# A change to a kernel

A Trainium2 kernel in raw Bass. Each change is traced through the code before it is run; then its result is given, and at the end why.

## The inputs

From the reference program:

~~~python
D_MODEL = 1024
BATCH = 1
SEQ = 512
DEPTH = 2
N_A = DEPTH // 2
N_B = DEPTH - N_A
PLE_DIM = 256
N_HEADS = 16
HEAD_DIM = 64
ROPE_DIM = 32
QK_DIM = HEAD_DIM + ROPE_DIM
Q_LORA = 384
KV_LORA = 256
MIX_WIDTH = N_HEADS * HEAD_DIM
MLA_IN = Q_LORA + KV_LORA + ROPE_DIM + MIX_WIDTH
SB_IN = 2 * MIX_WIDTH
ROPE_THETA = 10000.0
Q_BLOCK = 128
EPS = 1e-6
N_A_LAYERS = DEPTH // 2
N_B_LAYERS = DEPTH - N_A_LAYERS
CHUNK = 128
A_EXPAND = 2
A_WIDTH = A_EXPAND * D_MODEL
A_GROUPS = 16
A_GROUP_DIM = A_WIDTH // A_GROUPS
N_Q_HEADS = D_MODEL // HEAD_DIM
N_KV_HEADS = max(1, N_Q_HEADS // 8)
Q_PER_KV = N_Q_HEADS // N_KV_HEADS
B_WIDTH = N_Q_HEADS * HEAD_DIM
KV_WIDTH = N_KV_HEADS * HEAD_DIM
WINDOW = 128
EPS_2 = 1e-5
_drawn_inputs = setup_inputs
def setup_inputs(seed=0):
    out = dict(first_inputs(seed))
    for name, value in second_inputs(seed + 1).items():
        if name != "x":
            out[name + "_2"] = value
    return out
def setup_inputs(seed=0):
    import zlib
    import numpy as np
    out = dict(_drawn_inputs(seed))
    spreads = {}
    factors = {'mla_ln_g': 8.0,
     'mla_q_norm_g': 8.0,
     'mla_kv_norm_g': 8.0,
     'mla_q_head_g': 8.0,
     'mla_k_head_g': 8.0,
     'kv_ln_g': 8.0,
     'sb_ln_g': 8.0,
     'a_norm_g_2': 8.0,
     'a_ln_g_2': 31.36,
     'a_ln_b_2': 28.855,
     'a_bs_2': 8.0,
     'kv_norm_g_2': 23.258,
     'b_kv_2': 19.404,
     'b_norm_g_2': 21.512,
     'b_bq_2': 8.0,
     'b_sinks_2': 182.264,
     'final_norm_g_2': 20.359}
    for name, (base, spread) in spreads.items():
        noise = np.random.default_rng([zlib.crc32(name.encode()), seed]).standard_normal(out[name].shape)
        drawn = base * np.exp(spread * noise) if base else spread * noise
        out[name] = __import__('jax').numpy.asarray(drawn.astype(out[name].dtype))
    for name, factor in factors.items():
        out[name] = (out[name] * factor).astype(out[name].dtype)
    return out
~~~

## The kernel

This version passes the check below. Parts that the changes do not touch are left out, as marked.

~~~python
import numpy as np
from contextlib import ExitStack
import concourse.bass as bass
from concourse import mybir
F32 = mybir.dt.float32
F32R = mybir.dt.float32r
I32 = mybir.dt.int32
ALU = mybir.AluOpType
ACT = mybir.ActivationFunctionType
AX = mybir.AxisListType
P = 128
T = 512
MB = T // P
D = 1024
KD = D // P
HEADS = 16
PAIRS = HEADS // 2
HD = 64
ROPE = 32
QK = HD + ROPE
# ... lines 21 to 28 left out
KEY_COL = [0, 512, 896, 1152]
QRY_BANK = [(2, 0), (2, 128), (1, 0), (0, 0)]
QRY_COL = [0, 128, 384, 768]
TRI = 1280
PIECES = [([(1, 512, 384), (2, 896, 384)], 512, TRI), ([(0, 0, 512)], 0, 512)]
def constants():
# ... lines 35 to 37 left out
    inv_swa = (np.float32(10000.0) ** (-np.arange(0, HD, 2, dtype=np.float32) / np.float32(HD))).astype(np.float32)
    ang = (np.arange(T, dtype=np.float32)[:, None] * inv_swa[None, :]).astype(np.float32)
    cos, sin = np.cos(ang), np.sin(ang)
    cos2 = np.concatenate([cos, cos], 1).reshape(MB, P, HD).transpose(1, 0, 2).reshape(P, MB * HD)
    sin2 = np.concatenate([-sin, sin], 1).reshape(MB, P, HD).transpose(1, 0, 2).reshape(P, MB * HD)
# ... lines 43 to 54 left out
    at, cols = 0, {}
    for name, a in parts.items():
        cols[name] = (at, at + a.shape[1])
        at += a.shape[1]
# ... lines 59 to 65 left out
class Chain:
# ... lines 67 to 78 left out
    def end(self, count):
        assert self.n - self.n0 == self.per, (self.n - self.n0, self.per)
# ... lines 81 to 85 left out
def build(nc, ctx, ins, out, cols):
    sems = {}
    def S(name):
        if name not in sems:
            sems[name] = ctx.enter_context(nc.semaphore(name))
        return sems[name]
    base = 16512
    at = [base]
    ctx.enter_context(nc.sbuf_tensor("arena", [P, (nc.sbuf_usable_end - base) // 4 - 64], F32))
    def keep(name, shape, dt=F32):
        n = int(np.prod(shape[1:])) * 4
        t = nc.alloc_sbuf_tensor_at(name, shape, dt, offset=at[0])
        at[0] += (n + 31) // 32 * 32
        return t
# ... lines 100 to 107 stand in the diff
    SGM = at[0]
    sgm = [keep(f"sgm{s}", [P, T]) for s in range(2)]
    sq = [keep(f"sq{s}", [P, T]) for s in range(2)]
    acc = keep("acc", [P, T])
    rstd = keep("rstd", [P, T])
    ncst = cols["inv_mla"][1]
    cst = keep("cst", [P, ncst])
    ident, keep_t, inv_mla = (cst[:, slice(*cols[n])] for n in ("ident", "keep_t", "inv_mla"))
    ident_r = keep("ident_r", [P, P], F32R)
    neg_tri_r = keep("neg_tri_r", [P, P], F32R)
    neg_one_r = keep("neg_one_r", [P, P], F32R)
    causal_r = keep("causal_r", [P, P], F32R)
    strict_r = keep("strict_r", [P, P], F32R)
    window_r = keep("window_r", [P, 2 * P], F32R)
    ones = keep("ones", [P, P])
    gains_row = keep("gains_row", [64, P])
    gains = keep("gains", [P, 64])
    pos_i = keep("pos_i", [MB, P], I32)
    pos_f = keep("pos_f", [MB, P])
    pos = keep("pos", [P, MB])
    small = keep("small", [P, 640])
    assert at[0] % 32 == 0
    R2 = at[0]
    def put(name, shape, kb, dt=F32, of=None):
        off = (R2 if of is None else of) + int(kb * 1024)
        assert of is not None or off + int(np.prod(shape[1:])) * 4 <= nc.sbuf_usable_end, name
        return nc.alloc_sbuf_tensor_at(name, shape, dt, offset=off)
    ps = [nc.alloc_psum_tensor(f"ps{b}", [P, T], F32) for b in range(8)]
    a1h, a1l = put("a1h", [P, KD, T], 0, F32R), put("a1l", [P, KD, T], 16, F32R)
    x_tok = put("x_tok", [P, MB, D], 32)
    nmask = cols["window"][1] - cols["neg_tri"][0]
    masks = put("masks", [P, nmask], 12)
    p_tok = put("p_tok", [P, MB, PLE], 0, of=SGM)
    pTh, pTl = put("pTh", [P, 2, T], 52, F32R), put("pTl", [P, 2, T], 56, F32R)
    pe_out = put("pe_out", [P, KD, T], 32)
    cqh, cql = put("cqh", [P, 5, T], 0, F32R), put("cql", [P, 5, T], 10, F32R)
    q_tok = put("q_tok", [P, MB, HEADS * QK], 20)
# ... lines 145 to 156 stand in the diff
    head_g = put("head_g", [P, 2, QK], 76)
    rope_b = [put(f"rope_b{s}", [P, MB, ROPE], 84.5 + 0.5 * s) for s in range(2)]
    kT_sh = put("kT_sh", [P, KD, T], 32)
    v_sh = put("v_sh", [P, MB, D], 48)
    qT_sb = put("qT_sb", [P, KD, T], 64)
    k_both = [put(f"k_both{s}", [P, T], 12 + 2 * s, F32R) for s in range(2)]
    q_both = [put(f"q_both{s}", [P, T], 28 + 2 * s, F32R) for s in range(2)]
    q_low = put("q_low", [P, T], 26, F32R)
    KQ = k_both, q_both, q_low
    k_both0 = [put(f"k_both0{s}", [P, T], 2 * s, F32R, of=SGM) for s in range(2)]
    q_both0 = [put(f"q_both0{s}", [P, T], 4 + 2 * s, F32R, of=SGM) for s in range(2)]
    q_low0 = put("q_low0", [P, T], 8, F32R, of=SGM)
    KQ0 = k_both0, q_both0, q_low0
    def head_rows(s, other=False):
        return slice(HD * (s ^ other), HD * (s ^ other) + HD)
    v_pair2 = put("v_pair2", [P, MB, P], 10)
    sp = [put(f"sp{s}", [P, TRI], 5 * s) for s in range(2)]
    sp_h, sp_l = put("sp_h", [P, TRI], 16, F32R), put("sp_l", [P, TRI], 21, F32R)
    a_T = [put("a_T0", [P, TRI], 80), put("a_T1", [P, TRI], 4, of=SGM)]
# ... lines 176 to 180 left out
    v_ring = [put(f"v_ring{s}", [P, MB, P], 80 + 2 * s) for s in range(2)] + [put(f"v_ring{2 + s}", [P, MB, P], 2 * s, of=SGM) for s in range(2)]
    ln_g, ln_b = put("ln_g", [P, GW], 0, of=SG), put("ln_b", [P, GW], 8, of=SG)
# ... lines 183 to 185 left out
    k_dup = put("k_dup", [P, MB, 2, 2 * HD], 4)
# ... lines 187 to 193 left out
    bkv_all, bq_all = put("bkv_all", [P, KVW], 82), put("bq_all", [P, D], 0, of=SGM)
    cos2, sin2 = put("cos2", [P, MB, HD], 83), put("sin2", [P, MB, HD], 84)
    sink = put("sink", [P, HEADS], 85)
# ... lines 197 to 209 left out
    q_ss, k_ss = little(HEADS, MB), little(HEADS, MB)
# ... lines 211 to 216 left out
    minus_half = little(HEADS * MB)
    ang, turns = little(MB, 16), little(MB, 16)
    assert sm[0] <= 640, sm[0]
    sin_t = keep("sin_t", [P, MB, 16])
    cos_t = keep("cos_t", [P, MB, 16])
# ... lines 222 to 227 left out
    for name, n in (("h_mla", 8), ("latent", 5), ("o_mla", 8), ("p0", 2), ("x0", 8), ("h_kv", 8), ("h_sb", 8), ("o_sb", 8),
# ... lines 229 to 245 left out
    LINEARS = [
        Linear("mla_cq", w_in, 8, columns(0, 672, 336), True, A0, items("h_mla")),
        Linear("mla_gate", w_in, 8, columns(672, 1696), False, A0, items("h_mla")),
        Linear("q_up", ins["mla_w_q_up"][0], 3, columns(0, HEADS * QK, 4 * QK), True, CQ[:3], IQ),
        Linear("kv_up", ins["mla_w_kv_up"][0], 2, columns(0, 2048), True, CQ[3:], IL),
        Linear("out0", ins["mla_w_out"][0], 8, columns(0, D), False, A0, items("o_mla")),
# ... lines 252 to 267 left out
        Linear("b_out", ins["b_w_out_2"][0], 8, columns(0, D), False, A0, items("o_b")),
    ]
    lin, loads, n_groups = {}, [], 0
    read_by = {"out0": ("src_ready", source(first_item["x0"]) - 1), "out1": ("src_ready", source(first_item["x1"]) - 1),
               "g_out": ("x_new", 24), "b_out": ("x_new", 32),
               "gate1": ("g_read", 0), "g_v": ("g_read", 8), "g_u": ("g_read", 24), "g_g": ("g_read", 40)}
    group_read = []
    for L in LINEARS:
        lin[L.name] = L
        L.load0, L.group0 = len(loads), n_groups
        L.read, L.read0 = read_by.get(L.name, (L.name + "_read", 0))
        for g, (c0, w) in enumerate(L.groups):
            group_read.append((L.read, L.read0 + 4 * (g + 1)))
            for k0 in range(0, L.kt, 2):
# ... lines 282 to 287 stand in the diff
        return 4 * (lin["q_up"].group0 % 2) + k % 4
    def end_load(name):
        return lin[name].load0 + lin[name].lpg * lin[name].n
    loaded = [S(f"loaded{s}") for s in range(4)]
    block = ctx.enter_context(nc.Block())
    GAIN = {"h_mla": 0, "h_kv": 8, "h_sb": 16, "h_g": 24, "h_bkv": 32, "h_bq": 40, "final": 48, "latent": 56, "q": 61, "k": 62}
    def gain(name, k=0, rows=P):
        c = GAIN[name] + k
        return gains[0:rows, c:c + 1]
    def parts(s):
        for name, bufs in (("h_mla", A0), ("latent", CQ), ("o_mla", A0), ("p0", PT_), ("x0", A1), ("h_kv", A0), ("h_sb", A1), ("o_sb", A0),
                           ("p1", PT_), ("x1", A1), ("h_g", A0), ("y", Y), ("h_bkv", A1), ("h_bq", A0), ("o_b", A0)):
            k = s - first_item[name]
            if 0 <= k < len(bufs):
# ... lines 302 to 304 left out
    def _(sp_):
# ... lines 306 to 308 left out
        def load(r, i=None):
# ... lines 310 to 314 left out
            src = src[:, :, c0:c0 + w] if i is None else src[:, :, bass.ds(i * (2 * T) + c0, w)]
            sp_.dma_start(stage[r % 4][:, 0:nk, 0:w], src).then_inc(loaded[r % 4], 16)
        for L in LINEARS:
            if L.name in LOOPED:
                with sp_.Fori(0, L.n // 2) as i:
                    for r in range(L.load0, L.load0 + 2 * L.lpg):
                        load(r, i)
            else:
                for r in range(L.load0, end_load(L.name)):
# ... lines 324 to 332 left out
    def _(pe):
# ... lines 334 to 337 left out
        def group(L, g, i=None, before={}):
            G = L.group0 + g
            for l, last in ((0, "o_read"), (1, "o2_read")):
                if G == lin[f"out{l}"].group0 + 1:
                    pe.wait_ge(S(last), HEADS)
                    pe.wait_ge(S("src_ready"), source(first_item[f"p{l}"] + 1))
            if G == lin["out1"].group0 + 1:
                pe.wait_ge(S("ws_ok"), 4)
            if G == lin["b_out"].group0 + 1:
                pe.wait_ge(S("ow_read"), HEADS)
            if G == lin["g_g"].group0 + 1:
# ... lines 349 to 355 left out
            def products(k, n):
                r = L.load0 + g * L.lpg + k // 2
                wh, wl, (ah, al) = w_hi[r % 2], w_lo[r % 2], L.acts[k]
                sl = slice(n * P, (n + 1) * P)
# ... lines 360 to 362 left out
            for k in range(L.kt):
                r = L.load0 + g * L.lpg + k // 2
# ... lines 365 to 379 left out
        def linear(name, r=None, before={}, late={}):
            L = lin[name]
# ... lines 382 to 388 left out
        norm_bank = {lin[name].group0 + 1: r + 1 for r, name in enumerate(("mla_cq", "sh_k", "g_v", "b_q"))}
# ... lines 390 to 420 left out
        def latents(first, last):
            def do():
                G = lin["q_up"].group0
# ... lines 424 to 434 left out
        def to_T(s, ring, sem, bank=7):
# ... lines 436 to 442 left out
        def mla_k(h, s):
            pe.wait_ge(S("qT_ok"), h + 1)
            to_T(s, k_ring, "kT_done")
        def mla_scores(h, s, first):
            pe.wait_ge(S("kT_ok"), h + 1)
            if not first:
                pe.wait_ge(S("exp_done"), MB * h)
            for j in reversed(range(MB)):
                b, c = QRY_BANK[j]
                n = (j + 1) * P
                pe.matmul(ps[b][:, c:c + n], qT[s][0:QK, j * P:(j + 1) * P], kT[s][0:QK, 0:n],
                          start=j != 0, stop=False, skip_group_check=True)
                pe.matmul(ps[b][:, c + j * P:c + n], ident_r[:, :], causal_r[:, :], start=False, stop=True, skip_group_check=True)\
# ... lines 456 to 462 stand in the diff
                for j in range(q + 1):
                    b, c = KEY_BANK[j]
                    t = pe.transpose(ps[3 + b][:, c + (q - j) * P:c + (q - j + 1) * P],
# ... lines 466 to 479 stand in the diff
            mla_scores(a, 0, first)
            if first:
                pe.wait_ge(S(group_read[G + 3][0]), group_read[G + 3][1])
            mla_q(b, 1)
            if not first:
                mla_values(a - 1, i - 1, False)
            mla_k(b, 1)
            mla_probs_T(a, first)
            mla_scores(b, 1, False)
            if not last:
                mla_q(a + 2, 0)
            mla_values(a, i, first)
            if not last:
                mla_k(a + 2, 0)
            mla_probs_T(b, False)
        G = lin["kv_up"].group0
        assert G % 2 == 0
# ... lines 497 to 507 left out
        def on_the_way(l):
            assert lin[f"out{l}"].group0 % 2 == 0
            def extra_inputs():
                pe.wait_ge(S("p_in"), 16 * (l + 1))
                for k in range(2):
                    for m in range(MB):
                        t = pe.transpose(ps[4 + k][:, m * P:(m + 1) * P], p_tok[:, m, k * P:(k + 1) * P], ident)
                    t.then_inc(S("p_T"), 1)
            def spatial_weights():
                pe.wait_ge(S("o2_read"), HEADS)
                pe.wait_ge(S("src_ready"), source(first_item["p1"] + 1))
                pe.wait_ge(S("ws_in"), 16)
                for g in range(GROUPS):
                    t = pe.transpose(ps[4 + g // 4][:, (g % 4) * P:(g % 4 + 1) * P], ws_tok[:, g, :], ident)
                    if g % 4 == 3:
                        t.then_inc(S("ws_T"), 1)
# ... lines 524 to 530 stand in the diff
        linear("sh_k", 1)
        linear("sh_v")
        linear("sb_gate")
        def sb_scores(s, kq):
            kb, qb, ql = kq[0][s], kq[1][s], kq[2]
            for j in reversed(range(MB)):
                b, c = KEY_BANK[j]
                n = T - j * P
                bank = ps[3 * s + b]
                kk, qq = slice(j * P, (j + 1) * P), slice(j * P, T)
                pe.matmul(bank[:, c:c + n], kb[:, kk], qb[:, qq], start=j != 2, stop=False, skip_group_check=True)
                pe.matmul(bank[:, c:c + n], kb[head_rows(s), kk], ql[head_rows(s), qq], start=False, stop=False, skip_group_check=True)
                t = pe.matmul(bank[:, c:c + P], ident_r[:, :], strict_r[:, :], start=False, stop=False, skip_group_check=True)
                if j < 2:
                    t.then_inc(S("z_done"), 1)
        def sb_tails(h, s):
            for j in reversed(range(MB)):
# ... lines 548 to 550 left out
                for k in range(j, MB):
# ... lines 552 to 554 left out
                    pe.matmul(to, w[:, :], sp_h[:, KEY_COL[k]:KEY_COL[k] + n], start=False, stop=False, skip_group_check=True)
                    t = pe.matmul(to, w[:, :], sp_l[:, KEY_COL[k]:KEY_COL[k] + n], start=False, stop=k == MB - 1, skip_group_check=True)
            t.then_inc(S("tail_done"), 1)
        def sb_values(h, s, pair):
            pe.wait_ge(S("a_done"), h + 1)
            pe.wait_ge(S("v2_ok"), pair + 1)
            if not (isinstance(h, int) and h < 2):
                pe.wait_ge(S("o2_read"), h - 1)
            for j in range(MB):
                t = pe.matmul(ps[6 + s][:, j * P:T], v_pair2[:, j, :], a_T[s][:, KEY_COL[j]:KEY_COL[j] + T - j * P],
                              start=j == 0, stop=j == MB - 1, skip_group_check=True)
            t.then_inc(S("o2_done"), 1)
        def sb_step(h, s, pair, scores=True):
            sb_tails(h, s)
            sb_values(h - 1, 1 - s, pair if s else pair - 1)
# ... lines 570 to 574 left out
        G = lin["sb_q"].group0
        assert G % 2 == 0
# ... lines 577 to 600 left out
        for s in range(2):
            sb_step(HEADS - 2 + s, s, PAIRS - 1, scores=False)
        sb_values(HEADS - 1, 1, PAIRS - 1)
# ... lines 604 to 608 left out
        assert lin["g_g"].group0 % 2 == 0
        with pe.Fori(0, GROUPS // 4) as i:
            for s in range(4):
# ... lines 612 to 615 left out
                for c in range(MB):
                    t = pe.matmul(ps[4 + s][:, c * P:(c + 1) * P], v_ring[s][:, c, :], wsT[:, bass.ds(g, 1), :],
                                  start=c == 0, stop=c == MB - 1, skip_group_check=True)
# ... lines 619 to 623 left out
        G = lin["b_gate"].group0
        assert G % 2 == 1
# ... lines 626 to 637 left out
        def win_scores(h, s, e):
            rows = slice(HD * s, HD * s + HD)
            for n in range(MB):
                bank, c = ps[W_SCORES[s] + n // 2], (n % 2) * 256
                q = bqT[rows, n * P:(n + 1) * P]
                if n == 0:
                    pe.matmul(bank[:, P:2 * P], q, k2T[rows, e, 0:P], start=True, stop=False, skip_group_check=True)
                    pe.matmul(bank[:, P:2 * P], ident_r[:, :], window_r[:, P:2 * P], start=False, stop=True, skip_group_check=True)
                else:
                    pe.matmul(bank[:, c:c + 256], q, k2T[rows, e, (n - 1) * P:(n + 1) * P], start=n == 2, stop=False, skip_group_check=True)
                    t = pe.matmul(bank[:, c:c + 256], ident_r[:, :], window_r[:, :], start=False, stop=True, skip_group_check=True)
# ... lines 649 to 656 left out
        def win_values(h, s, e, first=False):
# ... lines 658 to 660 left out
            for j in range(MB):
                n = min(256, T - j * P)
                t = pe.matmul(ps[W_OUT][:, j * P:j * P + n], v_dup[:, e, j, :], pwT[s][:, j, 0:n],
                              start=j == 0, stop=j == MB - 1, skip_group_check=True)
            t.then_inc(S("ow_done"), 1)
        def win_q(i, bank=W_Q):
            pe.wait_ge(S("bq_ok"), i + 1)
            if not (isinstance(i, int) and i == 0):
# ... lines 669 to 672 left out
        def win_step(h, s, i, before, after, q=True):
# ... lines 674 to 680 left out
            if before is not None:
                win_values(h - 1, 1 - s, before, first=isinstance(h, int) and h == 1)
# ... lines 683 to 699 left out
        pe.wait_ge(S("wexp_done"), HEADS)
        linear("b_out", before={1: lambda: win_values(HEADS - 1, 1, 1)})
        for k in range(KD):
            pe.wait_ge(S("fin_ready"), k + 1)
            if k % 4 == 0:
                G = lin["b_out"].group0 + k // 4
                pe.wait_ge(S(group_read[G][0]), group_read[G][1])
            if k == 5:
                for n, (sem, count, t) in enumerate((("acc_done", 7 * 4 + 6, acc), ("sq_done", 8 * 4 + 8, sq[1]))):
                    pe.wait_ge(S(sem), count)
                    for m in range(MB):
                        last = pe.matmul(result_bank(3, 1)[:, T - MB + m:T - MB + m + 1], t[:, m * P:(m + 1) * P], ones[:, 0:1],
                                         start=n == m == 0, stop=n == 1, skip_group_check=True)
# ... lines 713 to 718 left out
    def _(act):
# ... lines 720 to 725 left out
        def split(r, i=None):
# ... lines 727 to 733 left out
            act.activation(w_hi[r % 2][:, 0:nk, 0:w], stage[r % 4][:, 0:nk, 0:w], ACT.Copy).then_inc(S("hi_ready"), 1)
        def hi(s):
# ... lines 736 to 740 left out
            else:
                act.wait_ge(S("src_ready"), source(s))
                act.activation(h, src, ACT.Copy).then_inc(S("act_hi"), 1)
        def used(name):
            act.wait_ge(S("ring_used"), end_load(name))
        def group_done(L, g, i=None):
            act.wait_ge(S("ring_used"), L.load0 + (g + 1) * L.lpg + (0 if i is None else i * 2 * L.lpg))
        def linear(name, read=None, extra=(), first=None, further=False, near=False):
            L, extra = lin[name], list(extra)
            def reads(g, banks, i=None):
                if read:
                    if L.load0 + (g + 1) * L.lpg < len(loads):
# ... lines 753 to 755 left out
            def groups(count, i=None):
                for g in range(count):
                    for j in range(L.lpg):
                        split_to(L.load0 + g * L.lpg + j + 1, i)
# ... lines 760 to 763 left out
                end = L.load0 + count * L.lpg
# ... lines 765 to 771 left out
            if name in LOOPED:
                n = 3 if further else 1 if near else 2
                split_to(L.load0 + n - 1)
                assert ahead[0] == L.load0 + n
                with act.Fori(0, L.n // 2) as i:
                    ahead[0] = L.load0 + n
# ... lines 778 to 781 left out
            assert not extra
# ... lines 783 to 787 left out
        def chunk(t, k):
            return t[:, k, :] if isinstance(k, int) else t[:, bass.ds(k, 1), :]
# ... lines 790 to 793 left out
        def copy_to(t):
            def read(L, g, n, bank):
                act.activation(chunk(t, 4 * g + n), bank[:, :], ACT.Copy).then_inc(S(L.read), 1)
# ... lines 797 to 814 left out
        def the_masks():
            act.wait_ge(S("masks_in"), 16)
            m0 = cols["neg_tri"][0]
            for t, name in ((neg_tri_r, "neg_tri"), (causal_r, "causal"), (strict_r, "strict_t"), (window_r, "window")):
                a, b = cols[name]
                act.activation(t[:, :], masks[:, a - m0:b - m0], ACT.Copy).then_inc(S("masks_ok"), 1)
            act.wait_ge(S("cst_in"), 16)
            act.activation(ident_r[:, :], ident, ACT.Copy).then_inc(S("masks_ok"), 1)
# ... lines 823 to 852 left out
        def kv_read(L, g, n, bank):
            act.activation(kv_tok[:, n, 4 * g:4 * g + 4, :], bank[:, :].rearrange("p (h d) -> p h d", h=4), ACT.Identity,
# ... lines 855 to 857 left out
        def k_squares(g):
            act.wait_ge(S("kv_up_read"), MB * (g + 1))
            squares(kv_tok[:, :, 4 * g:4 * g + 4, 0:HD], 4 * HD, lin["q_up"].n + g)
        act.wait_ge(S("kr_ok"), 1)
        linear("q_up", q_read)
        def head_T(h, s, sem, to, g, ok, bank=7):
            act.wait_ge(S(sem), h + 1)
            if not (isinstance(h, int) and h < 2):
# ... lines 866 to 871 left out
        def probs(h, s, first=False, between=None):
            if not first:
                act.wait_ge(S("pT_done"), h)
            for r, j in enumerate(reversed(range(MB))):
                if r == (1 if first else 2) and between:
                    between()
                act.wait_ge(S("nb_done"), MB * h + (r + 1 if j > 1 else MB))
                b, c = QRY_BANK[j]
                n = (j + 1) * P
                scale = q_ss[:, h, j:j + 1] if isinstance(h, int) else q_ss[:, bass.ds(h, 1), j]
                act.activation(pr[:, QRY_COL[j]:QRY_COL[j] + n], ps[b][:, c:c + n], ACT.Exp, bias=nb[:, j:j + 1],
                               scale=scale, accum_out=ssum[:, j:j + 1]).then_inc(S("exp_done"), 1)
        def probs_T(h, first=False):
# ... lines 885 to 891 stand in the diff
        def mla_pair(i, first=False, last=False):
            a, b = 2 * i, 2 * i + 1
            probs(a, 0, first, lambda: head_T(b, 1, "qT_done", qT, "q", "qT_ok"))
            head_T(b, 1, "kT_done", kT, "k", "kT_ok")
# ... lines 896 to 902 stand in the diff
                k_squares(lin["kv_up"].n - 1)
            if not first:
                o_hi(i - 1, a0h, "o_read", "o_mla")
            probs(b, 1, between=None if last else lambda: head_T(a + 2, 0, "qT_done", qT, "q", "qT_ok"))
            if not last:
                head_T(a + 2, 0, "kT_done", kT, "k", "kT_ok")
            probs_T(b)
        mla_pair(0, first=True)
# ... lines 911 to 916 stand in the diff
            for s in items(f"p{l}", 0, 2):
                hi(s)
        def x_hi(l):
            def read(L, g, n, bank):
                hi(first_item[f"x{l}"] + 4 * g + n)
            return read
        def sigmoid(l, r, after):
            def read(L, g, n, bank):
                k = 4 * g + n
                if k >= 2:
                    act.wait_ge(S("x_new"), 8 * r + k - 1)
                act.activation(sgm[k % 2][:, :], bank[:, :], ACT.Sigmoid).then_inc(S(L.read), 1)
                if k:
# ... lines 930 to 947 left out
        def soft(h, s, first=False):
            done = []
            for p, (parts_, a, b) in enumerate(PIECES):
# ... lines 951 to 955 left out
                done.append(link.mark(t))
            for p, (_, a, b) in enumerate(PIECES):
                link.wait(done[p])
                done[p] = link.mark(act.activation(sp[s][:, a:b], sp[s][:, a:b], ACT.Exp, scale=-1.0))
            for p, (_, a, b) in enumerate(PIECES):
                link.wait(done[p])
                act.activation(sp[s][:, a:b], sp[s][:, a:b], ACT.Ln, bias=1.0).then_inc(S("soft_done"), 1)
        def weights(h, s, first=False):
# ... lines 964 to 966 left out
            for b, (c, n) in enumerate(((0, T), (T, 384), (896, 384))):
                t = act.activation(a_T[s][:, c:c + n], ps[3 * s + b][:, 0:n], ACT.Exp)
            t.then_inc(S("a_done"), 1)
        def sb_values(i, first=False):
            if not first:
                act.wait_ge(S("o2_done"), 2 * i)
            vs = v_sh[:, :, i * P:(i + 1) * P] if isinstance(i, int) else v_sh[:, :, bass.ds(i * P, P)]
            act.activation(v_pair2[:, :, :], vs, ACT.Copy).then_inc(S("v2_ok"), 1)
        def q_twice(pair, s, kq):
            q = qT_sb[head_rows(s), pair, :] if isinstance(pair, int) else qT_sb[head_rows(s), bass.ds(pair, 1), :]
            act.activation(kq[1][s][head_rows(s, True), :], q, ACT.Copy).then_inc(S("q_twice"), 1)
# ... lines 978 to 1020 left out
        def g_silu(L, g, n, bank):
# ... lines 1022 to 1026 left out
            for m in (n - 1, n):
                act.wait_ge(S("src_ready"), 4 * g + (m + source(first_item["y"])))
                act.activation(chunk(yh, 4 * g + m), tmp[m % 2][:, :], ACT.Copy).then_inc(S("act_hi"), 1)
# ... lines 1030 to 1032 left out
        with act.Fori(0, GROUPS // 4) as i:
            for s in range(4):
                g = 4 * i + s
                act.wait_ge(S("sv_free"), g + 1)
                act.activation(v_ring[s][:, :, :], v_g[:, bass.ds(g, 1), :, :], ACT.Copy).then_inc(S("vr_ok"), 1)
        act.preload_act_table_set("silu_and_others")
        linear("g_g", g_silu, further=True)
        def x_square(r, after=None):
# ... lines 1041 to 1051 left out
        def win_q(i, first=False, bank=W_Q):
# ... lines 1053 to 1055 left out
            act.activation(bqT[:, :], ps[bank][:, :], ACT.Copy, scale=HD ** -0.5).then_inc(S("bqT_ok"), 1)
        def win_probs(h, s):
            act.wait_ge(S("wnb_done"), h + 1)
            if not (isinstance(h, int) and h < 2):
# ... lines 1060 to 1066 left out
        def win_probs_T(h, s):
            act.wait_ge(S("wT_done"), h + 1)
            if not (isinstance(h, int) and h < 2):
                act.wait_ge(S("ow_done"), h - 1)
            flat = pwT[s][:, :, :].rearrange("p j c -> p (j c)")
            act.activation(flat[:, 0:T], ps[W_PROBS][:, :], ACT.Copy)
            act.activation(flat[:, T:T + 384], ps[W_PROBS + 1][:, 0:384], ACT.Copy).then_inc(S("pwT_ok"), 1)
# ... lines 1074 to 1084 left out
        def keys_and_q():
            for e in range(2):
                act.wait_ge(S("k2_T"), e + 1)
                act.activation(k2T[:, e, :], ps[W_SCORES[1] + e][:, :], ACT.Copy).then_inc(S("k2_ok"), 1)
# ... lines 1089 to 1096 left out
        split_to(lin["b_out"].load0 + 1)
# ... lines 1098 to 1106 left out
    def _(dve):
# ... lines 1108 to 1113 left out
        def split(r, i=None):
# ... lines 1115 to 1118 left out
            dve.tensor_tensor(w_lo[r % 2][:, 0:nk, 0:w], stage[r % 4][:, 0:nk, 0:w], w_hi[r % 2][:, 0:nk, 0:w], ALU.subtract)\
               .then_inc(S("lo_ready"), 1)
        def lo(s):
# ... lines 1122 to 1124 left out
            if name in ROUND:
                dve.scalar_tensor_tensor(l, xT[:, k, :], gain(name, k), h, ALU.mult, ALU.subtract).then_inc(S("act_lo"), 1)
            else:
                dve.tensor_tensor(l, src, h, ALU.subtract).then_inc(S("act_lo"), 1)
# ... lines 1129 to 1131 left out
        def group_done(L, g, i=None):
            dve.wait_ge(S("ring_used"), L.load0 + (g + 1) * L.lpg + (0 if i is None else i * 2 * L.lpg))
        def linear(name, read=None, extra=(), then=None, first=None, further=False, near=False):
            L, extra = lin[name], list(extra)
            def reads(g, banks, i=None):
                if read:
                    if L.load0 + (g + 1) * L.lpg < len(loads):
                        group_done(L, g, i)
                    at = g if i is None else g + 2 * i
                    for n in banks:
                        read(L, at, n, ps[4 * ((L.group0 + g) % 2) + n])
                        if then and n % 2:
                            then(at, n - 1)
            def groups(count, i=None):
                for g in range(count):
                    for j in range(L.lpg):
                        split_to(L.load0 + g * L.lpg + j + 1, i)
# ... lines 1149 to 1152 left out
                end = L.load0 + count * L.lpg
# ... lines 1154 to 1160 left out
            if name in LOOPED:
                n = 3 if further else 1 if near else 2
                split_to(L.load0 + n - 1)
                assert ahead[0] == L.load0 + n
                with dve.Fori(0, L.n // 2) as i:
                    ahead[0] = L.load0 + n
# ... lines 1167 to 1170 left out
            assert not extra
        def chunk(t, k):
            return t[:, k, :] if isinstance(k, int) else t[:, bass.ds(k, 1), :]
# ... lines 1174 to 1184 left out
        def norm(r, eps, name):
            def do():
                bank = ps[4 * ((lin[name].group0 + 1) % 2) + 3]
# ... lines 1188 to 1196 left out
        def normed_to(t, r, scale=None):
            def read(L, g, n, bank):
                dve.wait_ge(S("rstd_ok"), r + 1)
                k = 4 * g + n
                to = t[n % 2][:, :] if isinstance(t, list) else chunk(t, k)
                if isinstance(t, list):
# ... lines 1203 to 1251 left out
        def tables():
            dve.wait_ge(S("sin_ok"), 2)
            dve.wait_ge(S("head_in"), 32)
            for w in range(2):
                lo_g = head_g[:, w:w + 1, HD:HD + 16].to_broadcast([P, MB, 16])
                hi_g = head_g[:, w:w + 1, HD + 16:QK].to_broadcast([P, MB, 16])
# ... lines 1258 to 1286 left out
        def head_sums(ss, n, name, later=()):
            def read(L, g, m, bank):
                if m < MB - 1 or g in later:
                    return
                step = g + (0 if name == "q" else lin["q_up"].n) + 1
# ... lines 1292 to 1303 left out
        G = lin["kv_up"].n - 1
        linear("kv_up", head_sums(k_ss, 4 * HD, "k", (G,)), near=True)
        dve.wait_ge(S("q_ss_ok"), 4)
        def maxima(h):
            def scaled(j, n):
                link.wait(n)
                scale = q_ss[:, h, j:j + 1] if isinstance(h, int) else q_ss[:, bass.ds(h, 1), j]
                dve.scalar_tensor_tensor(nb[:, j:j + 1], mx[:, j:j + 1], -1.0, scale, ALU.mult, ALU.mult).then_inc(S("nb_done"), 1)
            last = None
            for r, j in enumerate(reversed(range(MB))):
                b, c = QRY_BANK[j]
                dve.wait_ge(S("s_done"), MB * h + (r + 1 if j > 1 else MB))
                n = link.mark(dve.tensor_reduce(mx[:, j:j + 1], ps[b][:, c:c + (j + 1) * P], AX.X, ALU.max))
                if last:
                    scaled(*last)
                last = (j, n)
            scaled(*last)
        def normalize(h):
            for r, j in enumerate(reversed(range(MB))):
                dve.wait_ge(S("exp_done"), MB * h + (r + 1))
                link(dve.reciprocal(rsum[:, j:j + 1], ssum[:, j:j + 1]))
# ... lines 1325 to 1335 stand in the diff
            rows = slice(HD * s, HD * s + HD)
            g = sg[rows, pair, :] if isinstance(pair, int) else sg[rows, bass.ds(pair, 1), :]
            dve.tensor_tensor(tmp[0][rows, :], bank[rows, :], g, ALU.mult).then_inc(S(read), 1)
        def o_lo(pair, h, l, name):
            dve.wait_ge(S("act_hi"), pair + (first_item[name] + 1))
            dve.tensor_tensor(chunk(l, pair), tmp[0][:, :], chunk(h, pair), ALU.subtract).then_inc(S("act_lo"), 1)
        def mla_pair(i, first=False):
            a, b = 2 * i, 2 * i + 1
            maxima(a)
            normalize(a)
            if not first:
                o_gate(a - 1, 1, i - 1, ps[6], "o_done", "o_read", "o_mla")
            probs_T(a, first)
            maxima(b)
            if first:
                head_sums(k_ss, 4 * HD, "k")(lin["kv_up"], G, MB - 1, None)
            if not first:
                o_lo(i - 1, a0h, a0l, "o_mla")
            normalize(b)
            o_gate(a, 0, i, ps[6], "o_done", "o_read", "o_mla")
            probs_T(b)
        dve.wait_ge(S("sg_ready"), 8)
        mla_pair(0, first=True)
        with dve.Fori(1, PAIRS - 1) as i:
            link.begin(i, 1, 16)
# ... lines 1361 to 1368 stand in the diff
                s = first_item[f"p{l}"] + k
                dve.wait_ge(S("p_T"), 2 * l + k + 1)
                tmp_free(f"p{l}", k)
                dve.tensor_copy(tmp[s % 2][:, :], ps[4 + k][:, :]).then_inc(S("src_ready"), 1)
            return make
        def add_out(l):
            def read(L, g, n, bank):
                k = 4 * g + n
                dve.tensor_tensor(xT[:, k, :], xT[:, k, :], bank[:, :], ALU.add).then_inc(S("src_ready"), 1)
                if 0 < k < 4:
                    lo(first_item[f"x{l}"] + k - 1)
            return read
        def add_gated(r, after):
# ... lines 1382 to 1391 left out
        def rest_of_layer(l, r, after, meanwhile=nothing):
# ... lines 1393 to 1408 left out
        def soft(h, s, first=False):
            done = []
            for p, (parts_, a, b) in enumerate(PIECES):
# ... lines 1412 to 1418 left out
                dve.tensor_tensor(sp_l[:, a:b], sp[s][:, a:b], sp_h[:, a:b], ALU.subtract).then_inc(S("sp_done"), 1)
        def sb_pair(i, first=False, second=False):
            a, b = 2 * i, 2 * i + 1
            if not first:
# ... lines 1423 to 1425 left out
                o_gate(a - 2, 0, i - 1, ps[6], "o2_done", "o2_read", "o_sb")
            soft(b, 1)
            if not first:
                o_gate(a - 1, 1, i - 1, ps[7], "o2_done", "o2_read", "o_sb")
        linear("sb_q", normed_to(qT_sb, 1, HD ** -0.5), [nothing] * 7 + [lambda: soft(0, 0, first=True)], near=True)
# ... lines 1431 to 1438 left out
        for s in range(2):
            o_gate(HEADS - 2 + s, s, PAIRS - 1, ps[6 + s], "o2_done", "o2_read", "o_sb")
# ... lines 1441 to 1459 left out
        def v_normed(m):
            def do():
                dve.wait_ge(S("bn_ok"), 1)
                dve.tensor_scalar(v_g[:, :, m, :], v_g[:, :, m, :], bn_mv[:, m, 0:1], bn_rs[:, m:m + 1], ALU.subtract, ALU.mult)\
                   .then_inc(S("v_n"), 1)
            return do
        def two_gated(g, n):
            ks = [4 * g + n, 4 * g + n + 1]
            for s, k in enumerate(ks):
                dve.wait_ge(S("gs_ready"), k + 1)
                dve.tensor_tensor(chunk(ug, k), chunk(ug, k), sgm[s][:, :], ALU.mult).then_inc(S("sgm_free"), 1)
            for s, k in enumerate(ks):
                dve.wait_ge(S("sgm_free"), k + 3)
                dve.wait_ge(S("act_lo"), k + (first_item["y"] - 1))
                dve.tensor_tensor(tmp[s][:, :], chunk(ug, k), v_g[:, k, :, :] if isinstance(k, int) else v_g[:, bass.ds(k, 1), :, :],
                                  ALU.mult).then_inc(S("src_ready"), 1)
            for s, k in enumerate(ks):
                dve.wait_ge(S("act_hi"), k + (first_item["y"] + 1))
                dve.tensor_tensor(chunk(yl, k), tmp[s][:, :], chunk(yh, k), ALU.subtract).then_inc(S("act_lo"), 1)
        linear("g_u", normed_to(ug, 2), [v_moments] + [v_normed(m) for m in range(MB)], near=True)
        dve.wait_ge(S("bs_in"), 16)
        with dve.Fori(0, GROUPS // 4) as i:
            for s in range(4):
                g = 4 * i + s
                dve.wait_ge(S("sv_free"), g + 5)
                bias = bs_all[:, bass.ds(g, 1), :].to_broadcast([P, MB, P])
                dve.tensor_tensor(v_g[:, bass.ds(g, 1), :, :], ps[4 + s][:, :].rearrange("p (c t) -> p c t", c=MB), bias, ALU.add)\
# ... lines 1487 to 1489 left out
        def add_x(r, after=None):
# ... lines 1491 to 1506 left out
        def win_maxima(h, s):
# ... lines 1508 to 1511 left out
            link(dve.tensor_scalar(nb_w[s], mx, (sink[:, h:h + 1] if isinstance(h, int) else sink[:, bass.ds(h, 1)]), -1.0, ALU.max, ALU.mult))
            dve.tensor_scalar(es_w[s], nb_w[s], (sink[:, h:h + 1] if isinstance(h, int) else sink[:, bass.ds(h, 1)]), None, ALU.add).then_inc(S("wnb_done"), 1)
# ... lines 1514 to 1521 left out
        def win_pair(i, first=False, last=False):
# ... lines 1523 to 1526 left out
            if not first:
                o_gate(a - 1, 1, i - 1, ps[W_OUT], "ow_done", "ow_read", "o_b")
# ... lines 1529 to 1533 left out
            o_gate(a, 0, i, ps[W_OUT], "ow_done", "ow_read", "o_b")
# ... lines 1535 to 1543 left out
        split_to(lin["b_out"].load0 + 1)
        o_gate(HEADS - 1, 1, PAIRS - 1, ps[W_OUT], "ow_done", "ow_read", "o_b")
# ... lines 1546 to 1553 left out
    def _(pool):
# ... lines 1555 to 1559 left out
        for w, name in enumerate(("mla_q_head_g", "mla_k_head_g")):
# ... lines 1561 to 1570 left out
        def chunk(t, k):
            return t[:, k, :] if isinstance(k, int) else t[:, bass.ds(k, 1), :]
# ... lines 1573 to 1586 left out
        head_root(k_ss, "k_ss", 0)
        pool.wait_ge(S("kr_ok"), 1)
        pool.wait_ge(S("k_ss_ok"), 1)
        def mla_head(h, s, first=False):
            if not first:
                pool.wait_ge(S("kT_done"), h - 1)
            one = isinstance(h, int)
            q = q_tok[:, :, h * QK:(h + 1) * QK] if one else q_tok[:, :, bass.ds(h * QK, QK)]
            k = kv_tok[:, :, h, 0:HD] if one else kv_tok[:, :, bass.ds(h, 1), 0:HD]
            r = k_ss[:, h, :] if one else k_ss[:, bass.ds(h, 1), :]
            r = r.rearrange("p (m o) -> p m o", o=1) if one else r.rearrange("p o m -> p m o")
            pool.tensor_copy(q_ring[s][:, :, 0:HD], q[:, :, 0:HD])
            rotate(q_ring[s][:, :, HD:QK], q[:, :, HD:QK], 0, s, "qk_ring")
# ... lines 1600 to 1609 stand in the diff
        pool.wait_ge(S("k_ss_ok"), 4)
# ... lines 1611 to 1618 stand in the diff
            kb, qb, ql = kq[0][s], kq[1][s], kq[2]
            def of_pair(t, cs=slice(0, T)):
                return t[head_rows(s), pair, cs] if isinstance(pair, int) else t[head_rows(s), bass.ds(pair, 1), cs]
            for t, h in ((kT_sh, kb), (qT_sb, qb)):
                last = pool.tensor_copy(h[head_rows(s), :], of_pair(t))
            link(last)
            for t, h, l in ((kT_sh, kb, kb[head_rows(s, True), :]), (qT_sb, qb, ql[head_rows(s), :])):
                for c in (T // 2, 0):
                    cs = slice(c, c + T // 2)
                    last = pool.tensor_tensor(l[:, cs], of_pair(t, cs), h[head_rows(s), cs], ALU.subtract)
            last.then_inc(S("kq_ok"), 1)
        pool.wait_ge(S("sh_k_read"), 8)
        pool.wait_ge(S("sb_q_read"), 4)
# ... lines 1632 to 1644 left out
        pool.wait_ge(S("kq_ok"), HEADS)
        pool.wait_ge(S("q_twice"), HEADS)
        pool.dma_start(ws_tok[:, :, :], ins["a_ws_2"][0].rearrange("g t s -> t g s")).then_inc(S("ws_in"), 16)
        pool.wait_ge(S("o2_read"), HEADS)
# ... lines 1649 to 1671 left out
        def rotate_pair(src):
# ... lines 1673 to 1676 left out
            pool.tensor_tensor(r, src, table(cos2, 0, HD), ALU.mult)
            pool.tensor_tensor(t[:, :, :, 0:32], src[:, :, :, 32:HD], table(sin2, 0, 32), ALU.mult)
            link(pool.tensor_tensor(t[:, :, :, 32:HD], src[:, :, :, 0:32], table(sin2, 32, HD), ALU.mult))
# ... lines 1680 to 1683 left out
        for half in range(2):
            pool.tensor_tensor(k_dup[:, :, :, half * HD:(half + 1) * HD], r, t, ALU.add).then_inc(S("kv_dup"), 1)
        for half in range(2):
            pool.tensor_copy(v_dup[:, :, :, half * HD:(half + 1) * HD].rearrange("p e m d -> p m e d"),
# ... lines 1688 to 1691 left out
        def win_rotate(i):
            if not (isinstance(i, int) and i == 0):
                pool.wait_ge(S("bqT_done"), i)
            r, t = rotate_pair((bq_tok[:, :, i * P:(i + 1) * P] if isinstance(i, int) else bq_tok[:, :, bass.ds(i * P, P)]).rearrange("p m (e d) -> p m e d", e=2))
            pool.tensor_tensor(bqr[:, :, :], bqr[:, :, :], bq_t[:, :, :], ALU.add).then_inc(S("bq_ok"), 1)
        def win_o_lo(i):
            pool.wait_ge(S("act_hi"), i + (first_item["o_b"] + 1))
            pool.tensor_tensor(chunk(a0l, i), tmp[0][:, :], chunk(a0h, i), ALU.subtract).then_inc(S("act_lo"), 1)
# ... lines 1700 to 1716 left out
def kernel(**inputs):
# ... lines 1718 to 1723 left out
    for name in ("mla_q_head_g", "mla_k_head_g"):
        gains += [np.reshape(inputs[name], -1)[:HD], np.ones(P - HD, inputs[name].dtype)]
    gains.append(np.ones(64 * P - sum(g.size for g in gains), gains[0].dtype))
# ... lines 1727 to 1733 left out
~~~

## The check

Each version is built for the chip and then run in the instruction-level simulator with its race detector on. The run must end, and the outputs must be finite and agree with the reference within bounds. A version can fail by a data race, a semaphore race, a deadlock, NaN or inf, wrong values, a read of memory that it has not written, or a refusal by the build. The simulator fills memory that was never written with NaN and refuses most reads of bytes that still belong to an earlier tile.

## Change 1, to the kernel above

~~~diff
--- before.py
+++ after.py
@@ -100,8 +100,11 @@
     xT = keep("xT", [P, KD, T])
     a0h, a0l = keep("a0h", [P, KD, T], F32R), keep("a0l", [P, KD, T], F32R)
     stage = [keep(f"stage{s}", [P, 2, T]) for s in range(4)]
-    w_hi = [keep(f"w_hi{s}", [P, 2, T], F32R) for s in range(2)]
-    w_lo = [keep(f"w_lo{s}", [P, 2, T], F32R) for s in range(2)]
+    w_hi, w_lo = [], []
+    for s in range(2):
+        RING = at[0]
+        w_hi.append(keep(f"w_hi{s}", [P, 2, T], F32R))
+        w_lo.append(keep(f"w_lo{s}", [P, 2, T], F32R))
     SG = at[0]
     sg = keep("sg", [P, KD, T])
     tmp = [keep(f"tmp{s}", [P, T]) for s in range(2)]
@@ -145,12 +148,12 @@
     kv_tok = put("kv_tok", [P, MB, HEADS, 2 * HD], 44)
     proj = put("proj", [P, MB, 672], 20)
     pr = put("pr", [P, TRI], 0)
-    prT = put("prT", [P, TRI], 5)
+    prT_h, prT_l = put("prT_h", [P, TRI], 5, F32R), put("prT_l", [P, TRI], 0, F32R, of=RING)
     lat_sq = put("lat_sq", [P, MB, 672], 4)
     sq_tok = put("sq_tok", [P, MB, 4 * QK], 4, of=SGM)
     qT = [put(f"qT{s}", [P, T], 10 + 2 * s) for s in range(2)]
     kT = [put(f"kT{s}", [P, T], 14 + 2 * s) for s in range(2)]
-    v_pair = put("v_pair", [P, MB, P], 18)
+    v_h = put("v_h", [P, MB, P], 18, F32R)
     q_ring = [put(f"q_ring{s}", [P, MB, QK], 76 + 1.5 * s) for s in range(2)]
     k_ring = [put(f"k_ring{s}", [P, MB, QK], 79 + 1.5 * s) for s in range(2)]
     rope = put("rope", [P, 5, MB, ROPE], 82)
@@ -282,6 +285,8 @@
                 loads.append((L, k0, min(2, L.kt - k0), c0, w))
         n_groups += L.n
     LOOPED = ("g_g",)
+    assert lin["out0"].load0 % 2 == 0
+    v_l = put("v_l", [P, MB, P], 6, F32R, of=RING)
     def result_bank(m, half):
         return ps[4 * ((lin["b_out"].group0 + half) % 2) + m]
     def lat_bank(k):
@@ -456,7 +461,7 @@
                     .then_inc(S("s_done"), 1)
         def mla_probs_T(h, first):
             if not first:
-                pe.wait_ge(S("pT_a"), h)
+                pe.wait_ge(S("pT_a"), 3 * h)
                 pe.wait_ge(S("pT_b"), h)
             for n, q in enumerate(reversed(range(MB))):
                 pe.wait_ge(S("p_ready"), MB * h + (n + 1))
@@ -466,14 +471,18 @@
                                      pr[:, QRY_COL[q] + j * P:QRY_COL[q] + (j + 1) * P], ident)
             t.then_inc(S("pT_done"), 1)
         def mla_values(h, pair, first):
-            pe.wait_ge(S("pT_a"), h + 1)
-            pe.wait_ge(S("pT_b"), h + 1)
+            pe.wait_ge(S("pT_a"), 3 * h + 3)
             pe.wait_ge(S("v_ok"), pair + 1)
+            pe.wait_ge(S("v_lo"), pair + 1)
             if not first:
                 pe.wait_ge(S("o_read"), h)
             for j in range(MB):
-                t = pe.matmul(ps[6][:, j * P:T], v_pair[:, j, :], prT[:, KEY_COL[j]:KEY_COL[j] + T - j * P],
-                              start=j == 0, stop=j == MB - 1, skip_group_check=True)
+                at = slice(KEY_COL[j], KEY_COL[j] + T - j * P)
+                if j == 0:
+                    pe.wait_ge(S("pT_b"), h + 1)
+                pe.matmul(ps[6][:, j * P:T], v_h[:, j, :], prT_h[:, at], start=j == 0, stop=False, skip_group_check=True)
+                pe.matmul(ps[6][:, j * P:T], v_l[:, j, :], prT_h[:, at], start=False, stop=False, skip_group_check=True)
+                t = pe.matmul(ps[6][:, j * P:T], v_h[:, j, :], prT_l[:, at], start=False, stop=j == MB - 1, skip_group_check=True)
             t.then_inc(S("o_done"), 1)
         def mla_pair(i, first=False, last=False):
             a, b = 2 * i, 2 * i + 1
@@ -524,7 +533,7 @@
             if l:
                 return {2: extra_inputs, 6: spatial_weights}
             return {1: lambda: mla_values(HEADS - 1, PAIRS - 1, False), 2: extra_inputs}
-        pe.wait_ge(S("pT_a"), HEADS)
+        pe.wait_ge(S("pT_a"), 3 * HEADS)
         linear("out0", before=on_the_way(0))
         linear("proj0")
         linear("gate0")
@@ -885,7 +894,8 @@
             act.wait_ge(S("pT_done"), h + 1)
             if not first:
                 act.wait_ge(S("o_done"), h)
-            act.activation(prT[:, 0:T], ps[3][:, :], ACT.Copy).then_inc(S("pT_a"), 1)
+            for b, (c, n) in enumerate(((0, T), (T, 384), (896, 384))):
+                act.activation(prT_h[:, c:c + n], ps[3 + b][:, 0:n], ACT.Copy).then_inc(S("pT_a"), 1)
         def o_hi(pair, buf, sem, name):
             act.wait_ge(S(sem), 2 * pair + 2)
             act.activation(chunk(buf, pair), tmp[0][:, :], ACT.Copy).then_inc(S("act_hi"), 1)
@@ -896,7 +906,7 @@
             if not first:
                 act.wait_ge(S("o_done"), a)
             hs = slice(2 * i, 2 * i + 2) if isinstance(i, int) else bass.ds(2 * i, 2)
-            act.activation(v_pair[:, :, :].rearrange("p m (a d) -> p m a d", a=2), kv_tok[:, :, hs, HD:2 * HD], ACT.Copy)\
+            act.activation(v_h[:, :, :].rearrange("p m (a d) -> p m a d", a=2), kv_tok[:, :, hs, HD:2 * HD], ACT.Copy)\
                .then_inc(S("v_ok"), 1)
             probs_T(a, first)
             if first:
@@ -911,6 +921,7 @@
         with act.Fori(1, PAIRS - 1) as i:
             mla_pair(i)
         mla_pair(PAIRS - 1, last=True)
+        act.wait_ge(S("o_done"), HEADS)
         split_to(lin["out0"].load0 + 1)
         o_hi(PAIRS - 1, a0h, "o_read", "o_mla")
         def extra_inputs(l):
@@ -1325,11 +1336,12 @@
                 at = slice(QRY_COL[j], QRY_COL[j] + (j + 1) * P)
                 dve.tensor_scalar(pr[:, at], pr[:, at], rsum[:, j:j + 1], None, ALU.mult).then_inc(S("p_ready"), 1)
         def probs_T(h, first=False):
-            dve.wait_ge(S("pT_done"), h + 1)
             if not first:
                 dve.wait_ge(S("o_done"), h)
-            dve.tensor_copy(prT[:, T:T + 384], ps[4][:, 0:384])
-            dve.tensor_copy(prT[:, T + 384:TRI], ps[5][:, 0:384]).then_inc(S("pT_b"), 1)
+            for b, (c, n) in enumerate(((0, T), (T, 384), (896, 384))):
+                dve.wait_ge(S("pT_a"), 3 * h + (b + 1))
+                t = dve.tensor_tensor(prT_l[:, c:c + n], ps[3 + b][:, 0:n], prT_h[:, c:c + n], ALU.subtract)
+            t.then_inc(S("pT_b"), 1)
         def o_gate(h, s, pair, bank, done, read, name):
             dve.wait_ge(S(done), h + 1)
             dve.wait_ge(S("act_lo"), pair + first_item[name])
@@ -1361,8 +1373,8 @@
             mla_pair(i)
         link.end(PAIRS - 2)
         mla_pair(PAIRS - 1)
+        o_gate(HEADS - 1, 1, PAIRS - 1, ps[6], "o_done", "o_read", "o_mla")
         split_to(lin["out0"].load0 + 1)
-        o_gate(HEADS - 1, 1, PAIRS - 1, ps[6], "o_done", "o_read", "o_mla")
         o_lo(PAIRS - 1, a0h, a0l, "o_mla")
         def extra_input(l):
             def make(k):
@@ -1600,10 +1612,17 @@
             pool.tensor_tensor(k_ring[s][:, :, 0:HD], k, r.to_broadcast([P, MB, HD]), ALU.mult)
             pool.tensor_tensor(k_ring[s][:, :, HD:QK], rope[:, 4, :, :], r.to_broadcast([P, MB, ROPE]), ALU.mult)\
                 .then_inc(S("qk_ring"), 1)
+        def v_low(pair):
+            pool.wait_ge(S("v_ok"), pair + 1)
+            hs = slice(2 * pair, 2 * pair + 2) if isinstance(pair, int) else bass.ds(2 * pair, 2)
+            pool.tensor_tensor(v_l[:, :, :].rearrange("p m (a d) -> p m a d", a=2), kv_tok[:, :, hs, HD:2 * HD],
+                               v_h[:, :, :].rearrange("p m (a d) -> p m a d", a=2), ALU.subtract).then_inc(S("v_lo"), 1)
         for s in range(2):
             mla_head(s, s, first=True)
         head_root(k_ss, "k_ss", 1)
         for s in range(2):
+            if s:
+                v_low(0)
             mla_head(2 + s, s)
         for g in range(2, 4):
             head_root(k_ss, "k_ss", g)
@@ -1611,8 +1630,11 @@
         with pool.Fori(2, PAIRS) as i:
             link.begin(i, 2, 2)
             for s in range(2):
+                if s:
+                    v_low(i - 1)
                 mla_head(2 * i + s, s)
         link.end(PAIRS - 2)
+        v_low(PAIRS - 1)
         root(nrm, MB, "nrm_in", 2, "nrm_ok")
         pool.wait_ge(S("x_new"), 16)
         def kq_parts(pair, s, kq):
~~~

### Trace

1. The hunks in order.
   - Ring buffers `w_hi`/`w_lo` are interleaved by slot. `RING` ends as the start of slot 1.
   - `prT` becomes `prT_h` (R2+5 KiB) and `prT_l` (RING+0). `v_pair` becomes `v_h`.
   - `v_l` is placed at RING+6 KiB, with an assertion that `out0.load0` is even.
   - PE `mla_probs_T` and `mla_values`: `pT_a` counts three per head, a `v_lo` wait is added, and there are three matmuls per `j` into `ps[6]`.
   - PE before `out0`: `pT_a` threshold `3 * HEADS`.
   - ACT `probs_T`: copies `ps[3]`, `ps[4]`, `ps[5]`, with one increment each.
   - ACT: `v_h` copy, and a new `o_done` wait before the `out0` split.
   - DVE `probs_T`: subtracts over `ps[3..5]`, with one `pT_b` increment. `o_gate(15)` moves before `split_to`.
   - Pool: `v_low` is added, incrementing `v_lo`.

2. Space. Each ring tensor is 2*512*4 = 4096 bytes, so the total is unchanged. Slot 1 is `w_hi1` at RING+0..4 KiB and `w_lo1` at 4..8 KiB. `prT_l` is 1280*4 = 5120 bytes, covering 0..5 KiB. `v_l` is 4*128*4 = 2048 bytes, covering 6..8 KiB. They do not overlap each other and stay inside slot 1; slot 0 is untouched.

3. Is slot 1 live with weights while attention uses it? kv_up has one load per group (kt=2), and its groups call `split_to(L.load0 + g * L.lpg + j + 1)`. The last call names `out0.load0`, which is even and so in slot 0. The looped form shows that `split_to(r)` leaves `ahead` at r+1. DVE's kv_up is `near=True`, and the later `split_to(lin["out0"].load0 + 1)` then does only the slot 1 load. ACT's kv_up call is left out, but its matching explicit split is printed. That split now follows `act.wait_ge(S("o_done"), HEADS)` on ACT and `o_gate(15)` on DVE, which itself waits `o_done` 16. Head 15's readers of `prT_l` and `v_l` are finished by then.

4. Does that new wait deadlock? `mla_values(15)` runs at key 1 of `out0`. The keys go up to 6 while `out0` has two groups and kt=8, so they are k indices. k=0 and k=1 both use load `out0.load0`, which is already split in slot 0. Load +1 is needed only from k=2, after `o_done` reaches 16. There is no cycle.

5. Pool's `v_low`. `v_low(0)` stands between `mla_head(2,0)` and `mla_head(3,1)` and waits `v_ok` 1. ACT gives that in pair 0 after heads 0 and 1 only, and Pool made those first. PE's `mla_values(0)` needs `v_lo` 1 and, earlier, `mla_q(2)`, whose ring is filled before `v_low(0)`. Middle trip i=4: `v_low(3)` waits `v_ok` 4, from ACT's pair 3, after `mla_head(8)`; PE's pair 3 needs head 8's q before `mla_values(6)`, and that order matches. Last: `v_low(7)` waits `v_ok` 8. For reuse, ACT writes `v_h` for pair i only at `o_done >= 2i`, so both readers of the earlier `v_h` and `v_l` are done. The operands are SBUF only, as the Trainium skill's GPSIMD page requires. `link` counts are unaffected, since `v_low` calls no `link`.

6. Reuse of `prT_h` and `prT_l` in the steady state. ACT's `probs_T(h)` waits `o_done >= h`. `o_done` h required `pT_b >= h` at `j == 0`, so DVE's reads of the earlier `prT_h` are finished. DVE also waits `o_done >= h`. For h=0, DVE's first piece waits `pT_a` 1; for h=5, it waits 16, 17 and 18; for h=15, 46, 47 and 48. ACT reads bank 3+b before its increment and DVE reads it after, so the two engines do not share a bank at once. The removed `pT_done` wait is implied by `pT_a`. DVE's subtract has one PSUM input, which is legal.

7. Who else uses `ps[3]`? In the old code ACT alone read `ps[3]`, and DVE read `ps[4]` and `ps[5]`. Now DVE's b=0 subtract also reads `ps[3]`. Inside attention, PE's next transposes in `mla_probs_T(h)` wait `pT_a >= 3h` and `pT_b >= h`, which covers both readers for h=1..15.

8. After the last pair, is DVE's head 15 read of `ps[3]` finished before PE overwrites that bank? PE runs `mla_probs_T(15)`, then `pe.wait_ge(S("pT_a"), 3 * HEADS)`, then `linear("out0", ...)`. `on_the_way` asserts `lin[f"out{l}"].group0 % 2 == 0`, so by `ps[4 * ((L.group0 + g) % 2) + n]` group 0 writes `ps[0..3]`, with `ps[3]` at n=3. `pT_a` = 48 says only that ACT's three copies are done. DVE's read of `ps[3]` starts at `pT_a` 46 and its end is first signalled by `pT_b` = 16.

9. Does another wait cover it? `pT_b` 16 is waited in `mla_values(15)`, at key 1, after the k=0 products. k=0 needs weights load `out0.load0` (split back in kv_up) and `o_mla` item 0 (made in early pairs), neither of which follows DVE's last subtract. `o_read` HEADS is waited only for `out0.group0 + 1`. The lines inside `group` that walk k are left out. Still, if `mla_values(15)` preceded every product, the standalone `pT_a` wait would have had no purpose; it guarded `ps[3]` from k=0 onward.

10. Size of the window. DVE must finish `o_gate(14)` before its last `probs_T`, while ACT may start its copies as soon as `o_done` is 15. Its subtract of 512 columns can therefore lag the three ACT copies. The Trainium skill's PSUM page says a TensorE write and a VectorE read in one bank and quadrant collide, with no arbitration by the hardware. Even where timing is kind, no semaphore path joins the two accesses.

11. Weighing. Space, ring-slot reuse, Pool ordering and the new `o_done` waits all close. What remains is DVE's head 15 read of `ps[3]` against PE's first `out0` products at n=3, guarded only by ACT's semaphore. The forecast is a data race on PSUM bank 3 at the entry to `out0`; the remaining doubt lies in the unprinted lines of `group`.

Verdict before the run: it fails with a data race (chance of passing: 14 in 100).

### Result

The version failed with a data race.

~~~text
PsumBankConflict: PSUM bank conflict (core 0): PE WRITE(ps3) and the earlier DVE READ(ps3) both use PSUM bank 3, partitions 0-31, and nothing orders them: the earlier instruction is DVE instruction #449 and engine PE is only synchronized with DVE instructions through #447.
Prior Instruction I-9456 : DVE TensorTensor wait:S[pT_a]>=46 out=[dt.float32r@prT_l_98_set:[[1280, 128], [1, 512]]] in=[dt.float32@ps3_set:[[512, 128], [1, 512]], dt.float32r@prT_h_97_set:[[1280, 128], [1, 512]]] op=AluOpType.subtract 
Current Instruction I-1775 :  PE Matmult out=[dt.float32@ps3_set:[[512, 128], [1, 512]]] in=[dt.float32r@a0h_50_set:[[4096, 128], [1, 512]], dt.float32r@w_hi0_56_set+384:[[1024, 128], [1, 128]]] start_tensor_calc=True stop_tensor_calc=False tile_size=(128, 128) tile_position=(0, 0) 
~~~

## Trying a fix

Step 8 found this fault. DVE #449 is the `pT_a` >= 46 subtract of head 15 reading `ps3`; PE's `out0` product writes it, ordered only through DVE #447. PE needs `pT_b` at `HEADS` before `linear("out0", ...)`; the wait inside `mla_values` comes too late.

~~~diff
--- before.py
+++ after.py
@@ -535,4 +535,5 @@
             return {1: lambda: mla_values(HEADS - 1, PAIRS - 1, False), 2: extra_inputs}
         pe.wait_ge(S("pT_a"), 3 * HEADS)
+        pe.wait_ge(S("pT_b"), HEADS)
         linear("out0", before=on_the_way(0))
         linear("proj0")
~~~

`pT_b` reaches 16 only after DVE's last subtract of head 15, so every DVE read of `ps[3]` precedes the first `out0` product. No cycle appears: that subtract needs `o_done` 15 and `pT_a` 48, both already issued on PE's side before the new wait, while `o_gate` of head 15 comes after it. The counts and the space stay unchanged. A second fault in left-out lines, likely around slot 1 of the ring, is the remaining risk. Chance of passing: 88 in 100.

The patched version passed the check.

The run confirms that `pT_b` 16 orders the pair without a deadlock; the patched version was not run on a chip. The patch cures the fault. It also holds back `out0`'s first products into `ps[0]` to `ps[2]`, which these subtracts do not read, and it waits for the subtracts from `ps[4]` and `ps[5]` as well as the one from `ps[3]`. The forecast's "both already issued on PE's side" is false of `pT_a` 48: ACT increments it, and PE waits for it. Its remark on slot 1 was a guess at left-out lines; no fault showed.

## Why change 1 failed

A wait on one reader's semaphore orders a later writer after that reader and what is ordered before its increment, and the bank rule asks for an order after every reader. DVE's subtract comes after ACT's increment to 46, and nothing orders it before the increments to 47 and 48, so ACT's count does not cover it. Before the change, DVE copied only `ps[4]` and `ps[5]`, and ACT alone read `ps[3]`, so PE's wait for `pT_a` at `HEADS` covered bank 3.

A chip is exposed too when the two overlap: the Trainium skill's PSUM page says a TensorE write and a VectorE read in one bank and quadrant collide without arbitration. No chip run is shown.

The trace in hindsight. The forecast of the trace was right. Steps 7 to 9 decided it: a second reader of `ps[3]`, PE holding only ACT's count, and DVE's last signal awaited too late.

Step 10 is wrong in one detail: ACT cannot start head 15's copies as soon as `o_done` is 15, because its `probs_T` first waits `pT_done` 16, which PE gives only after `mla_values(14)`. The subtract can still lag the copies, so the conclusion stands. Step 3 is not shown false, but it rests on left-out `split_to` lines, as does step 4; step 9 rests on left-out lines of `group`, whose doubt the message settles. The patched version keeps the slot 1 overlay, the `v_low` placement and the new `o_done` wait, and passes, which bears out the conclusions of steps 3 to 5 in the simulator.

To carry over. When a change gives a PSUM bank a second reading engine, check that every later writer of that bank is ordered after the new reader, by a wait on its semaphore or by a chain through another engine, including the first matmuls of the next phase. Rescaling the old reader's count adds no such order. The two readers need an order between them as well, which DVE's waits for `pT_a` give here.
